# A change to a kernel

A Trainium2 kernel in Tile. Each change is traced through the code before it is run; then its result is given, and at the end why.

## The inputs

From the reference program:

~~~python
D_MODEL = 1024
BATCH = 1
SEQ = 1024
DEPTH = 1
CHUNK = 128
GM_GROUPS = 8
GM_WIDTH = 512
GM_GROUP_DIM = GM_WIDTH // GM_GROUPS
N_HEADS = 8
N_KV_HEADS = 2
HEAD_DIM = 64
Q_PER_KV = N_HEADS // N_KV_HEADS
Q_WIDTH = N_HEADS * HEAD_DIM
KV_WIDTH = N_KV_HEADS * HEAD_DIM
WINDOW = 128
BLOCK = 128
N_BRANCH = 2
D_FF = ((-(-8 * D_MODEL // 3) + 255) // 256) * 256
IN_WIDTH = 2 * GM_WIDTH + Q_WIDTH + 2 * KV_WIDTH + N_BRANCH * D_MODEL
N_MOD = 6
EPS = 1e-6
NEG_INF = -1e30
kernel_name = "hybrid_gmlp_swa_alibi_adaln_encoder"
_drawn_inputs = setup_inputs
def setup_inputs(seed: int = 0) -> dict:
    key = jax.random.key(seed)
    ks = jax.random.split(key, 20)
    f32 = jnp.float32
    def nrm(k, shape, scale):
        return jax.random.normal(k, shape, f32) * scale
    def gain(k, shape):
        return 1.0 + 0.02 * jax.random.normal(k, shape, f32)
    L, D = DEPTH, D_MODEL
    return {
        "x": nrm(ks[0], (BATCH, SEQ, D), 1.0),
        "c": nrm(ks[1], (BATCH, D), 1.0),
        "w_ada": nrm(ks[2], (L, D, N_MOD * D), 0.5 * D ** -0.5),
        "b_ada": nrm(ks[3], (L, N_MOD * D), 0.02),
        "norm1_g": gain(ks[4], (L, D)),
        "w_in": nrm(ks[5], (L, D, IN_WIDTH), D ** -0.5),
        "gm_v_g": gain(ks[6], (L, GM_WIDTH)),
        "gm_w_s": nrm(ks[7], (L, GM_GROUPS, CHUNK, CHUNK), CHUNK ** -0.5),
        "gm_b_s": gain(ks[8], (L, GM_GROUPS, CHUNK)),
        "q_norm_g": gain(ks[9], (L, HEAD_DIM)),
        "k_norm_g": gain(ks[10], (L, HEAD_DIM)),
        "attn_sink": nrm(ks[11], (L, N_HEADS), 0.5),
        "w_a": nrm(ks[12], (L, GM_WIDTH, D), GM_WIDTH ** -0.5),
        "w_b": nrm(ks[13], (L, Q_WIDTH, D), Q_WIDTH ** -0.5),
        "w_o": nrm(ks[14], (L, D, D), D ** -0.5),
        "norm2_g": gain(ks[15], (L, D)),
        "w_ffn_in": nrm(ks[16], (L, D, 2 * D_FF), D ** -0.5),
        "w_ffn_out": nrm(ks[17], (L, D_FF, D), D_FF ** -0.5),
    }
def setup_inputs(seed=0):
    import zlib
    import numpy as np
    out = dict(_drawn_inputs(seed))
    spreads = {}
    factors = {'b_ada': 2.792,
     'norm1_g': 8.0,
     'gm_v_g': 8.0,
     'gm_b_s': 8.0,
     'q_norm_g': 8.0,
     'k_norm_g': 8.0,
     'attn_sink': 8.0,
     'norm2_g': 8.0}
    for name, (base, spread) in spreads.items():
        noise = np.random.default_rng([zlib.crc32(name.encode()), seed]).standard_normal(out[name].shape)
        drawn = base * np.exp(spread * noise) if base else spread * noise
        out[name] = __import__('jax').numpy.asarray(drawn.astype(out[name].dtype))
    for name, factor in factors.items():
        out[name] = (out[name] * factor).astype(out[name].dtype)
    return out
~~~

## The kernel

This version passes the check below. Parts that the changes do not touch are left out, as marked.

~~~python
from contextlib import ExitStack
import concourse.bass as bass
import concourse.tile as tile
from concourse import mybir
from concourse.masks import make_identity
from concourse._compat import with_exitstack
F32 = mybir.dt.float32
F32R = mybir.dt.float32r
BF16 = mybir.dt.bfloat16
AF = mybir.ActivationFunctionType
ALU = mybir.AluOpType
AX = mybir.AxisListType
PSUM = bass.MemoryType.PSUM
P = 128
D = 1024
S = 1024
KT = D // P
HALF = 512
NT = HALF // P
NB = S // P
GW = 512
GROUPS = 8
HD = 64
NH = 8
NKV = 2
QPK = NH // NKV
DFF = 2816
NF = DFF // P
EPS = 1e-6
NEG = -1e30
UNIT = 1024
FA, FB, FC = 2, 1, 4
# ... lines 33 to 39 stand in the diff
    WAIT = {"V": 0.08, "A": 0.08, "T": 0.4, "G": 0.1, "load": 3.5, "pair": 4.8, "row": 4.6, "none": 0.0, "store": 4.0}
    def __init__(self):
        self.ops, self.last, self.users = [], {}, {}
    def add(self, eng, cost, fn, reads=(), writes=()):
        n = len(self.ops)
        deps = set()
        for r in reads:
            if r in self.last:
                deps.add(self.last[r])
        for w in writes:
            deps.update(self.users.get(w, ()))
            if w in self.last:
                deps.add(self.last[w])
        for r in reads:
            self.users.setdefault(r, []).append(n)
        for w in writes:
            self.last[w], self.users[w] = n, []
        self.ops.append((eng, self.COST[cost], fn, deps, self.WAIT.get(cost, self.WAIT.get(eng))))
    def order(self, free):
        n = len(self.ops)
        late = [1e9] * n
        t = 0.0
        for i, (eng, cost, *_) in enumerate(self.ops):
            if eng == "T":
                late[i] = t
                t += cost
        for i in reversed(range(n)):
            for j in self.ops[i][3]:
                late[j] = min(late[j], late[i] - self.ops[j][1] - self.ops[j][4])
        queues = {e: [i for i in range(n) if self.ops[i][0] == e] for e in "VATDG"}
        now = {e: free.get(e, 0.0) for e in queues}
        done, start = {}, {}
        while len(start) < n:
            best = None
            for e, q in queues.items():
                for i in q[:1] if e in "TD" else q:
# ... lines 76 to 92 left out
def kernel_body(
    ctx: ExitStack,
    tc: tile.TileContext,
    xA: bass.AP,
    xB: bass.AP,
    xT: bass.AP,
# ... lines 99 to 115 left out
):
# ... lines 117 to 129 left out
    V, A, G, T = (Engine(e) for e in (nc.vector, nc.scalar, nc.gpsimd, nc.tensor))
# ... lines 131 to 138 left out
    psum = ctx.enter_context(pool("psum", 4, space=PSUM))
# ... lines 140 to 144 left out
        return psum.tile([P, 512], F32, tag="mm", name=nm("mm"))
    def at_bank():
        return psum.tile([P, 512], F32, tag="at", name=nm("at"))
# ... lines 148 to 164 left out
    def load(dst, src):
        ins = nc.sync.dma_start(dst, src)
        if not manual[0]:
            tc.keep_in_program_order(ins)
# ... lines 169 to 179 left out
    def raw_unit(src, halves=False):
        r = wpool.tile([P, UNIT], F32, tag="raw", name=nm("raw"))
        if halves:
            load(r.rearrange("p (h c) -> p h c", h=2),
                 src.rearrange("(h a) (b c) -> (a b) h c", h=2, b=2))
        else:
            load(r, src)
# ... lines 187 to 192 left out
        (eng or V).tensor_tensor(l, r, h.bitcast(F32), op=ALU.subtract)
        return h, l
    def mm3(out, a, b, first, last):
        T.matmul(out, a[0], b[0], start=first, stop=False)
        T.matmul(out, a[0], b[1], start=False, stop=False)
        T.matmul(out, a[1], b[0], start=False, stop=last)
    ident = const.tile([P, P], F32, tag="ident", name="ident")
    make_identity(nc, ident)
    ones = const.tile([P, P], F32, tag="ones", name="ones")
    V.memset(ones, 1.0)
    zeros = const.tile([P, P], F32R, tag="zeros", name="zeros")
    V.tensor_scalar(zeros, ones, 0.0, None, op0=ALU.mult)
# ... lines 205 to 208 left out
    epsc = const.tile([P, 1], F32, tag="epsc", name="epsc")
    V.memset(epsc, EPS)
# ... lines 211 to 214 left out
    def load_cond():
        load(cc[:, :80], cols)
    def silu_rows():
        pcs = [at_bank() for _ in range(2)]
        for i in range(KT):
            T.transpose(pcs[i // 4][:, (i % 4) * P : (i % 4 + 1) * P],
# ... lines 221 to 233 left out
    def ada_dot(r, col, cast=None, then=None, dot=None):
        c1 = slice(col, col + 1)
        if dot is None:
            dot = acc_mod[:, c1]
            V.scalar_tensor_tensor(out=r, in0=r, scalar=1.0, in1=silu_c, op0=ALU.mult, op1=ALU.mult,
                                   accum_out=dot)
# ... lines 240 to 249 left out
        A.activation(mod[:, c1], dot, AF.Identity, bias=added[:, c1], scale=factor)
    def ada_pair(k):
        r = midt(F32, 2)
        if k > 3:
            load(r.rearrange("p a b -> p (a b)"), w_ada1[k])
        else:
            for i in range(2):
                load(r[:, i, :], blocks(w_ada1[k])[i])
        return r
    x1d = dram.tile([D, S], F32, tag="x1d", name="x1d")
    hd = dram.tile([2, D, HALF], F32, tag="hd", name="hd")
    cd = dram.tile([P, D], F32, tag="cd", name="cd")
    pd = dram.tile([2, KT, 2, P, HALF], F32, tag="pd", name="pd")
    md = dram.tile([2, PLAIN_GATES * P, HALF], F32, tag="md", name="md")
    NP = NF // 2
    wS = dram.tile([NP, P, 4 * HALF], F32, tag="wS", name="wS")
    tA = dram.tile([NP, P, 4 * HALF], F32, tag="tA", name="tA")
    tB = dram.tile([NP, P, 4 * HALF], F32, tag="tB", name="tB")
    sO = dram.tile([KT // 2, P, 4 * HALF], F32, tag="sO", name="sO")
    sF = dram.tile([READY, P, 4 * HALF], F32, tag="sF", name="sF")
    apool_ctx = ExitStack()
    apool = apool_ctx.enter_context(pool("apool"))
    attp = apool_ctx.enter_context(pool("attp", 6))
    silu_c = apool.tile([P, D], F32, tag="silu_c", name="silu_c")
    rows = apool.tile([P, GW + 2 * HD + NH], F32, tag="rows", name="rows")
    vgain, gq, gk = rows[:, :GW], rows[:, GW : GW + HD], rows[:, GW + HD : GW + 2 * HD]
    sinkb = rows[:, GW + 2 * HD :]
    gqk = apool.tile([P, HD], F32, tag="gqk", name="gqk")
    nsink = apool.tile([P, NH], F32, tag="nsink", name="nsink")
    bias = apool.tile([P, NH, 384], BF16, tag="bias", name="bias")
    def attention_constants():
        load(rows, rowv.partition_broadcast(P))
        tc.keep_in_program_order(V.scalar_tensor_tensor(
            out=gqk, in0=gq, scalar=HD ** -0.5, in1=gk, op0=ALU.mult, op1=ALU.mult))
        V.tensor_scalar(nsink, sinkb, -1.0, None, op0=ALU.mult)
    def bias_base():
        d0, d1 = tmp()[:, :384], tmp()[:, :384]
        G.iota(d0, pattern=[[1, 384]], base=-P, channel_multiplier=-1,
# ... lines 288 to 301 stand in the diff
    def keep_going(bank, one, zero, n):
        for _ in range(n):
            T.matmul(bank, zero, one.unsqueeze(1).to_broadcast([P, 4, P]), start=False, stop=False)
    def rstd(sums, n, r):
        ms = sm(5, "ms")
        V.tensor_scalar(ms[:, :n], sums, 1.0 / D, EPS, op0=ALU.mult, op1=ALU.add)
        G.tensor_tensor(r[:, :n], ms[:, :n], nhalf[:, :n], op=ALU.pow)
    def col_rstd(ss, n, r):
        pt = at_bank()
        for i in range(n):
            T.matmul(pt[:, i : i + 1], ss[:, i * P : (i + 1) * P], ones[:, 0:1], start=True, stop=True)
        rstd(pt[:, :n], n, r)
    def spread(r, n):
        bc = at_bank()
        for i in range(n):
            T.transpose(bc[:, i * P : (i + 1) * P], r[:, i : i + 1].to_broadcast([P, P]), ident)
        return bc[:, : n * P]
    def ss_tile():
        return small.tile([P, 640], F32, tag="ss", name=nm("ss"), bufs=1)
    rcol = [const.tile([P, 5], F32, tag=f"rcol{i}", name=f"rcol{i}") for i in range(4)]
    def sumsq(src, first, ss):
        if first:
            A.activation(ss, src, AF.Square)
        else:
            q = tmp()
            A.activation(q, src, AF.Square)
            V.tensor_tensor(ss, ss, q, op=ALU.add)
    def modulate(src, rb, k, sc, sh, hH, hL, dst):
        shift = mod[:, sh + k : sh + k + 1]
        V.scalar_tensor_tensor(out=dst, in0=src, scalar=mod[:, sc + k : sc + k + 1], in1=rb,
                               op0=ALU.mult, op1=ALU.mult)
        A.activation(hH, dst, AF.Identity, bias=shift)
        V.scalar_tensor_tensor(out=hL, in0=dst, scalar=shift, in1=hH.bitcast(F32),
                               op0=ALU.add, op1=ALU.subtract)
    def split(src, dh, dl, eng=None):
        A.copy(dh, src)
        (eng or V).tensor_tensor(dl, src, dh.bitcast(F32), op=ALU.subtract)
    def kv_norms(banks, n):
        ms = sm(10, "kms")
        i = 0
        for bk, w in banks:
            m = w // 256
            kk = tmp()[:, : 2 * P].rearrange("p (t c) -> p t c", c=P)
            A.activation(kk[:, :m, :], bk[:, :w].rearrange("p (t c) -> p t c", c=256)[:, :, :P],
                         AF.Square)
# ... lines 347 to 367 left out
    def k_transpose(i, kds):
        n = len(kds)
        pt = at_bank()
        for h in range(NKV):
            for a, kd in enumerate(kds):
                o = (h * n + a) * P
                T.transpose(pt[:, o : o + P], kd[:, h].rearrange("p a b -> p (a b)"), ident)
# ... lines 375 to 378 left out
    def q_norm(q):
        qq = tmp()
        A.activation(qq, q, AF.Square)
        ms = sm(NH, "qms")
        V.tensor_reduce(out=ms, in_=qq.rearrange("p (h d) -> p h d", d=HD), axis=AX.X, op=ALU.add)
        V.tensor_scalar(ms, ms, 1.0 / HD, EPS, op0=ALU.mult, op1=ALU.add)
        r = sm(NH, "qrs")
        G.tensor_tensor(r, ms, nhalf[:, :NH], op=ALU.pow)
        return r
    def q_mult(q, r):
        q3 = q.rearrange("p (h d) -> p h d", d=HD)
        V.tensor_tensor(q3, q3, r.unsqueeze(2).to_broadcast([P, NH, HD]), op=ALU.mult)
# ... lines 391 to 400 left out
    def q_transpose(qhls, qdst):
        for g, qhl in enumerate(qhls):
            pt = at_bank()
            for j in range(4):
                T.transpose(pt[:, j * P : (j + 1) * P].bitcast(F32R),
# ... lines 406 to 412 left out
    def scores(b, koff, kv, qs):
# ... lines 414 to 418 left out
        for j in range(QPK):
            h = kv * QPK + j
            ps = at_bank()
            T.matmul(ps[:, :n], qs[:, h, :], kbuf[:, 0, kv, kc], start=True, stop=False)
            T.matmul(ps[:, :n], qs[:, h, :], kbuf[:, 1, kv, kc], start=False, stop=True)
            lb = attp.tile([P, 384], F32, tag="lb", name=nm("lb"), bufs=8)[:, :n]
            V.tensor_tensor_reduce(
                out=lb, in0=ps[:, :n], in1=bias[:, h, c0 : c0 + n], op0=ALU.add,
                op1=ALU.min, scale=-1.0, scalar=nsink[:, h : h + 1], accum_out=nmx[:, j : j + 1],
# ... lines 428 to 430 left out
    def exps(lbs, nmx, es, kv):
        V.tensor_tensor(es, sinkb[:, kv * QPK : (kv + 1) * QPK], nmx, op=ALU.add)
        den = sm(QPK, "den")
        for j in range(QPK):
            act[0] = after(A.activation(lbs[j], lbs[j], AF.Exp, bias=nmx[:, j : j + 1], scale=-1.0,
                                        accum_out=den[:, j : j + 1]), act[0])
        act[0] = after(A.activation(es, es, AF.Exp), act[0])
        return den
    def normalise(lbs, es, den):
        V.tensor_tensor(den, den, es, op=ALU.add)
        V.reciprocal(den, den)
        for j in range(QPK):
            V.tensor_scalar(lbs[j], lbs[j], den[:, j : j + 1], None, op0=ALU.mult)
    def transposed(lbs):
        pts = []
        for c in range(0, lbs[0].shape[-1], P):
            pt = at_bank()
            for j in range(QPK):
                T.transpose(pt[:, j * P : (j + 1) * P], lbs[j][:, c : c + P], ident)
# ... lines 450 to 454 left out
    def values(b, koff, kv, pts, vts, i, oH, oL):
        lo = window(b, koff)[0]
        po = at_bank()
        for sb, pt in enumerate(pts):
            vt = vts[lo + sb]
            for e in range(2):
                T.matmul(po, vt[:, kv, :], pt[e], start=sb + e == 0,
# ... lines 462 to 477 left out
    def merged_sums(p):
        t = mid.tile([P, 2048], F32, tag="mid", name=nm("wo"))
        for i in range(2):
            load(t[:, i * UNIT : (i + 1) * UNIT], w_o[2 * p + i])
        a11, a12, a21, a22 = (t[:, i * HALF : (i + 1) * HALF] for i in range(4))
# ... lines 483 to 498 left out
    def ada_late(r, col, row):
        V.scalar_tensor_tensor(out=r, in0=r, scalar=1.0, in1=row, op0=ALU.mult, op1=ALU.mult,
                               accum_out=acc_mod[:, col : col + 1])
        if col % 4 == 3:
            b = slice(col - 3, col + 1)
            if col < SH2:
                V.scalar_tensor_tensor(out=mod[:, b], in0=acc_mod[:, b], scalar=0.5, in1=base[:, b],
                                       op0=ALU.mult, op1=ALU.add)
            elif SC2 <= col < GT2:
                V.tensor_tensor(mod[:, b], acc_mod[:, b], g2c[:, col - SC2 - 3 : col - SC2 + 1], op=ALU.mult)
                V.tensor_tensor(mod[:, b], mod[:, b], base[:, b], op=ALU.add)
            else:
                V.tensor_tensor(mod[:, b], acc_mod[:, b], bada[:, b], op=ALU.add)
    def ada_next(n, row=None):
        for i in range(n):
            col = ada_queue.pop(0)
            if row is None or i:
                r = raw_unit(w_ada2[col - GT1])
            else:
                r = fps[0].tile([P, UNIT], F32, tag="ru", name=nm("ru"))
                load(r, w_ada2[col - GT1])
            ada_late(r, col, silu_c if row is None else row)
    def ada_load():
        r = midt(F32, 2)
        for i in range(2):
            col = ada_queue.pop(0)
            load(r[:, i, :], w_ada2[col - GT1])
            ada_loaded.append((r[:, i, :], col))
    def halo_mod(xh, k):
        A.activation(xh[:, k, :], xh[:, k, :], AF.Identity, scale=mod[:, SC1 + k : SC1 + k + 1],
                     bias=mod[:, SH1 + k : SH1 + k + 1])
    def x_rows(hf, k):
        return xB[k * P : (k + 1) * P, :] if hf else xA[:, k * HALF : (k + 1) * HALF]
    def half(hf):
        base = hf * NT
        koff = 0 if hf == 0 else NT - 1
        if hf == 0:
            in_order[0] = True
# ... lines 537 to 543 stand in the diff
                     xA[:, k * HALF : (k + n) * HALF])
                if k == 2:
                    load_cond()
            hd_store = lambda q, f: f(
                hd[0, q * HALF : (q + 1) * HALF, :].rearrange("(a p) t -> p a t", p=P), xt2[q])
            r = ada_pair(0)
            wq0, wk0 = (wpool.tile([P, UNIT], F32, tag="raw", name=nm("raw")) for _ in range(2))
            r1 = midt(F32, 2)
            load(r1[:, 0, :], blocks(w_ada1[1])[0])
            wq_half, wk_half = (blocks(w[0]) for w in (w_q, w_kv))
            load(wq0[:, :512], wq_half[0])
            load(wk0[:, :512], wk_half[0])
            load(r1[:, 1, :], blocks(w_ada1[1])[1])
# ... lines 557 to 563 stand in the diff
            sqs = [midt(F32, 4) for _ in range(2)]
            sq = [sqs[k // 4][:, k % 4, :] for k in range(KT)]
            add = lambda i, j: V.tensor_tensor(sq[i], sq[i], sq[j], op=ALU.add)
            square = lambda k: A.activation(sq[k], xt[k], AF.Square)
            def square_dve(k):
                V.tensor_tensor(sq[k], xt[k], xt[k], op=ALU.mult)
            def column_sums(q, last=False):
                for i in range(NT):
                    T.matmul(total[:, i * P : (i + 1) * P], q[:, i * P : (i + 1) * P], ones,
                             start=False, stop=last and i == NT - 1)
            square(0)
            square(1)
            add(0, 1)
            square(2)
            A.activation(silu_col, ccol, AF.Silu)
            cond = silu_rows()
            column_sums(sq[0])
            square(3)
            ada_base(V)
            add(2, 3)
            column_sums(sq[2])
            square_dve(5)
            square(4)
            add(4, 5)
            column_sums(sq[4])
            square(6)
            square_dve(7)
            silu_cond(cond)
            add(6, 7)
            column_sums(sq[6], True)
            root = sm(5, "ms")
            A.activation(root[:, :NT], total.rearrange("p (a b) -> p a b", b=P)[:, :, 0], AF.Sqrt, scale=1.0 / D, bias=epsc)
            wq, wk = ([wpool.tile([P, UNIT], F32R, tag=x, name=nm(x)) for x in ("wh", "wl")]
                      for _ in range(2))
            ada_dot(r[:, 0, :], SC1)
            V.reciprocal(rcol[0][:, :NT], root[:, :NT])
# ... lines 600 to 605 left out
            for i in range(NT):
                T.transpose(rp[:, i * P : (i + 1) * P], rcol[0][:, i : i + 1].to_broadcast([P, P]), ident)
            tot4 = at_bank()
            dot1 = tot4[:, 2 * P : 3 * P]
            for i in range(KT):
                T.matmul(dot1, r1[:, 0, i * P : (i + 1) * P], silu_col[:, i : i + 1].to_broadcast([P, P]),
# ... lines 612 to 616 left out
            in_order[0] = True
        nkv = NT + 1 - 2 * hf
        qps = [mm_bank() for _ in range(NT)]
        late = []
        if hf == 1:
            kbk = [at_bank() for _ in range(3)]
            kps = [kbk[t][:, :256] for t in range(nkv)]
        for k in range(KT):
            if hf == 0:
                x = xt[k]
                sh = mod[:, SH1 + k : SH1 + k + 1]
                if k < KT - 1:
                    r = ada_pair(k + 1) if k else r1
                V.scalar_tensor_tensor(
                    out=x, in0=x, scalar=mod[:, SC1 + k : SC1 + k + 1],
                    in1=rb if k else rp, op0=ALU.mult, op1=ALU.mult)
                A.activation(hH[k // 4][:, k % 4, :], x, AF.Identity, bias=sh)
                def low_part(w, w0, cs):
                    V.tensor_tensor(w[1][:, cs], w0[:, cs], w[0][:, cs].bitcast(F32), op=ALU.subtract)
                if k == 0:
                    first_cols, last_cols = slice(0, 512), slice(512, UNIT)
                    V.tensor_copy(wq[0][:, first_cols], wq0[:, first_cols])
                    low_part(wq, wq0, first_cols)
                    A.copy(wk[0][:, first_cols], wk0[:, first_cols])
                elif k == 1:
                    low_part(wk, wk0, first_cols)
                    low_part(wq, wq0, last_cols)
                elif k == 2:
                    low_part(wk, wk0, last_cols)
                if k:
                    for w, w0 in lows:
                        low_part(w, w0, slice(0, UNIT))
                lows = []
                if k == 0:
                    rb = ss_tile()[:, :HALF]
# ... lines 652 to 661 stand in the diff
                    for a in range(b.start, b.stop):
                        halo_mod(xh, a)
                    A.copy(hl4[:, b, :], xh[:, b, :])
                def halo_low(b):
                    V.tensor_tensor(hl4[:, b.start + KT : b.stop + KT, :], xh[:, b, :],
                                    hl4[:, b, :].bitcast(F32), op=ALU.subtract)
                def halo_products(b, wk):
                    for a in range(b.start, b.stop):
                        o = (a % 4) * 256
                        mm3(kps[NT], (hl4[:, a, :], hl4[:, KT + a, :]),
# ... lines 672 to 693 stand in the diff
                if k == 0:
                    A.copy(wq[0][:, last_cols], wq0[:, last_cols])
                elif k == 1:
# ... lines 697 to 706 stand in the diff
                        wk = w_next
                    else:
                        wq_next = w_next
                if k == KT - 2:
                    load(cd, silu_c)
                if k == KT - 1:
                    hd_store(0, load)
            elif k == 0:
                wq, wk = early.pop(0), early.pop(0)
            if hf == 1:
                if k in (0, 2, 4):
                    wq_raw = raw_unit(w_q[k // 2 + 1])
                if k == 2:
                    wk_raw = raw_unit(w_kv[1])
                if k == 4:
                    wk = unit(None, V, wk_raw)
                if k in (1, 3, 5):
                    wq_next = unit(None, V, wq_raw)
                for _ in range((0, 3, 3, 2, 2, 2, 2, 2)[k]):
                    ada_late(*ada_loaded.pop(0), silu_c)
                if k < 7:
                    ada_load()
            sts = [(hH[k // 4][:, k % 4, t * P : (t + 1) * P], hL[k // 4][:, k % 4, t * P : (t + 1) * P])
                   for t in range(NT)]
            ksts = sts if hf == 0 else sts[1:]
            oq, ok = (k % 2) * 512, (k % 4) * 256
            q_parts = [(qps[t], sts[t], wq, oq, 512, True, True) for t in range(NT)]
            k_parts = [(kps[t], ksts[t], wk, ok, 256, hf == 1, hf == 1 or t % 2)
                       for t in range(len(ksts))]
            for group in ((q_parts, k_parts) if hf == 1 and k == 4 else (q_parts + k_parts,)):
                if hf == 0:
                    if k == 4:
                        passes, late = [(e, q_parts) for e in range(3)], [(e, k_parts) for e in range(3)]
                    elif k == 0:
                        passes, late = [(0, group), (2, group), (1, q_parts)], [(1, k_parts)]
                    else:
                        passes, late = [(0, q_parts)] + late + [(0, k_parts), (1, group), (2, group)], []
                elif k == 0:
                    passes = [(e, part) for part in (q_parts[:3], q_parts[3:], k_parts) for e in (None, 2)]
# ... lines 746 to 765 stand in the diff
        if hf == 0:
            attention_constants()
            hd_store(1, ordered_store)
        vts = {}
        if hf == 1:
            G.tensor_copy(kbuf[:, :, :, 0 : 2 * P], kbuf[:, :, :, 3 * P : 5 * P].bitcast(F32))
            vts[0], vts[1] = halo_v[3], halo_v[4]
        qs = [midt(F32R, 16), midt(F32R, 16)]
        wvs = [unit(w_v[0], V)]
        in_order[0] = True
        qraw = midt(F32, 4)
# ... lines 777 to 788 stand in the diff
            for t in range(NT):
                cols = slice(t * P, (t + 1) * P)
                mm3(vps[t], (hH[k // 4][:, k % 4, cols], hL[k // 4][:, k % 4, cols]),
                     (wv[0][:, o : o + 512], wv[1][:, o : o + 512]), k == 0, k == KT - 1)
        srcs = [w_u[k] for k in range(4)] + [w_gb[0], w_ga[0], w_gb[1], w_ga[1], w_s]
        srcs += [w_ab[0], w_ab[1]]
        units = []
        ups = []
        gates0 = []
        due = [0]
        def prepare(eng=G):
            if srcs:
                units.append(unit(srcs.pop(0), eng))
        def begin_unit():
            r = raw_unit(srcs.pop(0))
            h, l = (wpool.tile([P, UNIT], F32R, tag=x, name=nm(x)) for x in ("wh", "wl"))
            A.copy(h, r)
            units.append((h, l))
            return lambda: V.tensor_tensor(l, r, h.bitcast(F32), op=ALU.subtract)
        def prepare_due():
            for _ in range(due[0]):
                prepare()
            due[0] = 0
        def gate_part(wg, pg, ks):
            for k in ks:
                kc = slice(k * P, (k + 1) * P)
                mm3(pg, (wg[0][:, kc], wg[1][:, kc]),
                    (hH[k // 4][:, k % 4, :], hL[k // 4][:, k % 4, :]), k == 0, k == KT - 1)
        def gate(wg):
            pg = mm_bank()
            gate_part(wg, pg, range(KT))
            return pg
        def u_filler(k, ts):
            wu = units[k // 2]
            if not ups:
                ups.extend(mm_bank() for _ in range(NT))
            o = (k % 2) * 512
            for t in ts:
                cols = slice(t * P, (t + 1) * P)
                mm3(ups[t], (hH[k // 4][:, k % 4, cols], hL[k // 4][:, k % 4, cols]),
                     (wu[0][:, o : o + 512], wu[1][:, o : o + 512]), k == 0, k == KT - 1)
            if k == KT - 1:
                for t in ts:
                    A.copy(ut[:, t, :], ups[t])
            if k % 2 and ts[-1] == NT - 1:
                due[0] += 1
        def gate_filler(i, ks):
            if ks[0] == 0:
                gates0.append(mm_bank())
            gate_part(units[4 + i], gates0[i], ks)
            if ks[-1] == KT - 1 and i < 2:
                due[0] += 1
        fillers = [(u_filler, k, (t, t + 1)) for k in range(KT) for t in (0, 2)]
        fillers += [(gate_filler, i, (k, k + 1)) for i in range(4) for k in range(0, KT, 2)]
        def fill(n):
            for _ in range(n):
                if fillers:
                    f = fillers.pop(0)
# ... lines 847 to 854 stand in the diff
        if hf == 0:
            halo_v.update(vts)
        v_product(1)
        wvs.append(unit(w_v[2], V))
        qr += [q_norm(qraw[:, t, :]) for t in range(2, NT)]
        kdt = mid.tile([P, 2048], F32, tag="mid", name=nm("kd")).rearrange(
            "p (t h a d) -> p t h a d", h=NKV, a=2, d=HD)
        scale_k = lambda ts: [k_scale(kraw[t], kr[:, 2 * t : 2 * t + 2], kdt[:, t]) for t in ts]
        turn_k = lambda t, n: k_transpose(t + 2 * hf, [kdt[:, i] for i in range(t, t + n)])
        scale_k((0, 1))
        v_product(2)
        q_mult(qraw[:, 0, :], qr[0])
        v_product(3)
        q0 = q_split(qraw[:, 0, :])
        turn_k(0, 2)
        scale_k(range(2, nkv))
        wvs.append(unit(w_v[3], V))
        q_mult(qraw[:, 1, :], qr[1])
        v_product(4)
        vH = midt(F32R, GROUPS)
        vL = midt(F32R, GROUPS)
        ut = midt(F32, NT)
        oH = midt(F32R, 4)
        oL = midt(F32R, 4)
        gH = midt(F32R, 4)
        gL = midt(F32R, 4)
        def q_step(s):
            i, kv = work[s]
            return scores(base + i, koff, kv, qs[i // 2][:, (i % 2) * 8 : (i % 2) * 8 + 8, :])
        work = [(i, kv) for i in range(NT) for kv in range(NKV)]
        nw = len(work)
        for t in range(NT):
            if t == NT - 1:
                den = exps(*sc, work[0][1])
                end_unit = begin_unit()
            q_transpose(q0, qs[t // 2][:, (t % 2) * 8 : (t % 2) * 8 + 8, :])
            if t < NT - 1:
# ... lines 892 to 894 left out
                if t == NT - 2:
                    A.activation(sm(QPK, "es"), ones[:, :QPK], AF.Exp)
                    sc = q_step(0)
                v_product(5 + t)
# ... lines 899 to 915 left out
        for s in range(nw):
# ... lines 917 to 921 left out
            if hf == 0:
# ... lines 923 to 926 left out
                if 0 < s <= NT:
                    row = raw_unit(xT[(s - 1) * P : s * P, :])
                    A.activation(row, row, AF.Square, accum_out=ssn[:, s - 1 : s])
# ... lines 930 to 938 left out
            if s == nw - 1:
                for vg in vgs:
                    act[0] = after(A.activation(vg, vg, AF.Gelu_apprx_tanh), act[0])
                for t, vg in enumerate(vgs[:3]):
                    V.tensor_tensor_reduce(
                        out=stream("hs"), in0=vg, in1=vg, op0=ALU.mult, op1=ALU.add,
                        scale=1.0, scalar=0.0, accum_out=vr[:, t : t + 1])
# ... lines 946 to 948 left out
            if s == nw - 1:
                A.activation(stream("hs"), vgs[3], AF.Square, accum_out=vr[:, 3:])
# ... lines 951 to 960 left out
        for t, vg in enumerate(vgs):
            cs = slice(t * HD, (t + 1) * HD)
            v3 = vg.rearrange("p (g d) -> p g d", d=HD)
            A.activation(vH[:, :, cs], v3, AF.Identity, scale=vr[:, t : t + 1])
# ... lines 965 to 989 left out
        def gate_act(pg):
            sg = tmp()
            A.activation(sg, pg, AF.Tanh, scale=0.5)
# ... lines 993 to 995 left out
        for ct in range(4):
            pt = at_bank()
            for t in range(NT):
                T.transpose(pt[:, t * P : (t + 1) * P], ut[:, t, ct * P : (ct + 1) * P], ident)
# ... lines 1000 to 1005 left out
        for d in range(KT):
# ... lines 1007 to 1024 left out
            if hf == 1 and d < 3:
                for t, h, q in (tokens_raw[:2], tokens_raw[2:3], tokens_raw[3:])[d]:
                    load(t, hd[h, q * HALF : (q + 1) * HALF, :].rearrange("(a p) t -> p a t", p=P))
            wab = wabs[d]
            ms = []
            for j, (o, br) in enumerate(((512, (oH, oL)), (0, (gH, gL)))):
# ... lines 1031 to 1035 left out
                if hf == 0 and (d, j) == (5, 0):
                    rb = spread(rcol[1], NT)
# ... lines 1038 to 1058 left out
            if d < 4:
                if d == 0:
                    rstd(ssn[:, :NT], NT, rcol[1])
                    xs = [midt(F32, 4), midt(F32, 4)]
                    for q in range(2):
                        load(xs[q], xB[q * HALF : (q + 1) * HALF, :].rearrange("(a p) t -> p a t", p=P))
            if d == 4:
                h_next.extend([[hid(), hid()], [hid(), hid()]])
# ... lines 1067 to 1076 left out
    Q = HALF
# ... lines 1078 to 1080 left out
        V.tensor_tensor(l, src, h.bitcast(F32), op=ALU.subtract)
# ... lines 1082 to 1094 left out
    def tokens_begin():
        x0, x1, m0, m1 = (midt(F32, 4) for _ in range(4))
        tokens_raw.extend(((m0, 1, 0), (x0, 0, 0), (x1, 0, 1), (m1, 1, 1)))
# ... lines 1098 to 1106 left out
        def t2_sum(k):
# ... lines 1108 to 1110 left out
            A.activation(b22h[:, k, :], x1[:, k, :], AF.Identity, bias=shift(k + 4))
# ... lines 1112 to 1179 left out
    def multiply(w, part, t, o, first):
        for k in range(4):
# ... lines 1182 to 1184 left out
            for j, (p, q) in enumerate(((h, x), (h, y), (l, x))):
                T.matmul(o, p, q, start=first and k + j == 0, stop=k == 3 and j == 2,
                         skip_group_check=True)
    def gate_products(hH, hL):
# ... lines 1189 to 1191 left out
        def load_p(d):
            out = {}
            if d < KT:
                for hf in (0, 1):
                    for g in (0, 1):
                        t = out[hf, g] = stream("xs" if hf else "hs")
                        load(t, pd[hf, d, g])
# ... lines 1199 to 1202 left out
        tokens.extend(tokens_late)
# ... lines 1204 to 1207 left out
        def ready_load(f):
            t = mid.tile([P, 2048], F32, tag="mid", name=nm("rf"))
            for i, w in enumerate((w_gate, w_up)):
                load(t[:, i * UNIT : (i + 1) * UNIT], w[f])
            ready.append(t)
        def ready_sum(f, n):
            t = ready[f]
            a11, a12, a21, a22 = (t[:, i * HALF : (i + 1) * HALF] for i in range(4))
            out, a, b = ((a22, a21, a22), (a21, a11, a21), (a11, a22, a11), (a12, a11, a12))[n]
            V.tensor_tensor(out, a, b, op=ALU.add)
            if n == 3:
                for i, q in enumerate((a11, a22, a12, a21)):
                    store(sF[f][:, i * HALF : (i + 1) * HALF], q)
# ... lines 1221 to 1226 left out
        for d in GD:
            banks = {}
            for i, (u, part, t, b, first) in enumerate(STEPS):
# ... lines 1230 to 1294 left out
                if i == 1:
                    V.tensor_tensor(s, bank, s, op=ALU.add)
                    A.activation(s, s, AF.Tanh, scale=0.5)
                elif i == 4:
                    V.tensor_tensor(c22, bank, c22, op=ALU.add)
                    A.activation(c22, c22, AF.Tanh, scale=-0.5)
# ... lines 1301 to 1303 left out
                elif i == 5:
                    V.tensor_tensor(v, bank, v, op=ALU.add)
                    A.activation(v, v, AF.Tanh, scale=0.5)
                    if d == KT - 1:
                        t1_low(1)
                elif i == 6:
                    c21 = tmp()
                    A.activation(c21, bank, AF.Tanh, scale=-0.5)
# ... lines 1312 to 1318 left out
    def out_products(merged):
# ... lines 1320 to 1332 left out
        add = plan.add
# ... lines 1334 to 1340 left out
            add("V", "v512", lambda: V.tensor_tensor(t[1][:, k, :], src[:, k, :],
                                                     t[0][:, k, :].bitcast(F32), op=ALU.subtract),
                [f"{sname}{k}", f"{name}h{k}"], [f"{name}l{k}"])
# ... lines 1344 to 1363 left out
        def fetch(key, parts):
            r = f"raw{count['raw'] % 3}"
            count["raw"] += 1
            def go():
                tiles[key] = wpool.tile([P, UNIT], F32, tag="raw", name=nm("raw"))
                for cs, src in parts:
                    load(tiles[key][:, cs], src)
            add("D", "load" if len(parts) == 1 else "pair", go, [], [r])
            return r
        def make(key, parts, to=None):
# ... lines 1374 to 1383 left out
            add("V", "v1024", lambda: split_low(tiles[key], *units[key]), [r, w + "h"], [w + "l"])
            names[key] = w
        names, fetched = {}, {}
        lo_, hi_, all_ = slice(0, HALF), slice(HALF, UNIT), slice(0, UNIT)
        def need(kind, p):
            if kind == "0":
                make((kind, p), [(all_, w_o[2 * p])])
            elif kind == "B":
                make((kind, p), [(cs, w_o[2 * (p + i) + 1][:, HALF:]) for i, cs in enumerate((lo_, hi_))])
            else:
                i = "AC".index(kind)
                make((kind, p), [(cs, sO[p][:, (2 * j + i) * HALF : (2 * j + i + 1) * HALF])
# ... lines 1396 to 1403 left out
        def product(p, name):
# ... lines 1405 to 1413 left out
            add("T", "mm", go, [w + "h", w + "l"] + [f"{t}{x}{k}" for x in "hl" for k in KS],
                ["b" + str(p) if b == "b" else "a" + str(p)])
        def accumulate(get, tn, p, b, sc, d, through=False):
            bank = f"{'b' if b == 'b' else 'a'}{p}"
            if through:
# ... lines 1419 to 1421 left out
                def copy():
                    tiles[key] = tmp()
                    A.activation(tiles[key], banks[p, b], AF.Identity, scale=sc[:, d : d + 1])
# ... lines 1425 to 1437 left out
        def square(get, tn, hf, d):
            if hf not in seen:
                seen.add(hf)
                def go():
                    sq[hf] = ss_tile()[:, :HALF]
                    A.activation(sq[hf], get(), AF.Square)
                add("A", "a512", go, [tn], ["ss"])
            else:
# ... lines 1446 to 1448 left out
                def go():
                    tiles[key] = tmp()
                    A.activation(tiles[key], get(), AF.Square)
                add("A", "a512", go, [tn], [q])
                add("V", "v512", lambda: V.tensor_tensor(sq[hf], sq[hf], tiles[key], op=ALU.add),
                    [q], ["ss"])
            add("G", "store", lambda: store(x1d[d * P : (d + 1) * P, hf * HALF : (hf + 1) * HALF], get()),
# ... lines 1456 to 1459 left out
        for p in range(NPAIR):
            add("D", "load", lambda p=p: load(c11[p], x_rows(0, 2 * p)), [], [f"c{p}"])
# ... lines 1462 to 1475 left out
        def new_rows(hf, q, old):
# ... lines 1477 to 1480 left out
            add("D", "none", go, [], [f"{old}{k}" for k in KS] + [f"{'gh'[hf]}{d}" for d in range(4 * q, 4 * q + 4)])
            for d in range(4 * q, 4 * q + 4):
                if hf or d % 2:
                    add("D", "row", lambda d=d: load(row(hf, d), x_rows(hf, d)), [], [rn(hf, d)])
        def even_rows(q):
            for d in (4 * q, 4 * q + 2):
                add("D", "row", lambda d=d: load(row(0, d), x1d[d * P : (d + 1) * P, :HALF]),
# ... lines 1488 to 1496 left out
        for n, (p, name) in enumerate(second):
# ... lines 1498 to 1506 left out
            elif n == 7:
                add("D", "none", new_firsts, [], [f"T2{x}{k}" for x in "hl" for k in KS]
# ... lines 1509 to 1526 left out
        def col_sums():
            norm["pt"] = at_bank()
            for i in range(NT):
                T.matmul(norm["pt"][:, i : i + 1], sq[0][:, i * P : (i + 1) * P], ones[:, 0:1],
                         start=True, stop=True)
        def root_ms():
            norm["ms"] = sm(5, "ms")
            V.tensor_scalar(norm["ms"][:, :NT], norm["pt"][:, :NT], 1.0 / D, EPS, op0=ALU.mult, op1=ALU.add)
        def root():
            G.tensor_tensor(rcol[2][:, :NT], norm["ms"][:, :NT], nhalf[:, :NT], op=ALU.pow)
        def spread_out():
            norm["rb"] = spread(rcol[2], NT)
# ... lines 1539 to 1545 left out
        def norm_high(k):
            x, hi, _, shift = second_norm(k)
            A.activation(hi, x, AF.Identity, bias=shift)
# ... lines 1549 to 1553 left out
        for n, (p, name) in enumerate(third):
            product(p, name)
            if n == 0:
                add("T", "few", col_sums, ["ss"], ["pt"])
                add("V", "small", root_ms, ["pt"], ["ms"])
                add("G", "pow", root, ["ms"], ["rcol"])
            elif n == 1:
                add("T", "few", spread_out, ["rcol"], ["rb"])
# ... lines 1562 to 1575 left out
        for q in range(2):
            add("T", "mm", None, [f"h{x}{k}" for x in "hl" for k in range(4 * q, 4 * q + 4)]
                + [names["g", 0] + x for x in "hl"], [])
        add("T", "few", None, ["ss"], [])
        plan.run({"V": 4.9, "A": 3.6, "T": 0.0})
        sums.extend((sq[0], sq[1]))
        early.extend(units[k, i] for k in "fg" for i in range(2))
# ... lines 1583 to 1714 left out
        V.tensor_tensor(out, a, b, op=ALU.add)
# ... lines 1716 to 1721 left out
        V.scalar_tensor_tensor(out=x[:, k, :], in0=x[:, k, :], scalar=mod[:, SC2 + col : SC2 + col + 1],
                               in1=rb, op0=ALU.mult, op1=ALU.mult)
# ... lines 1724 to 1728 left out
    def t2_sum(k):
        V.scalar_tensor_tensor(out=X0[:, k, :], in0=X1[:, k, :], scalar=SHA(k + 4),
                               in1=X0[:, k, :], op0=ALU.add, op1=ALU.add)
        A.activation(T2[0][:, k, :], X0[:, k, :], AF.Identity, scale=-1.0)
    def t2_low(k):
        V.scalar_tensor_tensor(out=T2[1][:, k, :], in0=X0[:, k, :], scalar=-1.0,
                               in1=T2[0][:, k, :].bitcast(F32), op0=ALU.mult, op1=ALU.subtract)
    def t34_sum(q, k):
        m = h2m[q][:, k, :]
        V.scalar_tensor_tensor(out=m, in0=X0[:, k, :], scalar=SHA(k + 4 * q), in1=m,
                               op0=ALU.subtract, op1=ALU.subtract)
# ... lines 1740 to 1742 left out
        V.scalar_tensor_tensor(out=t[1][:, k, :], in0=X1[:, k, :], scalar=SHA(k + 4),
                               in1=t[0][:, k, :].bitcast(F32), op0=ALU.add, op1=ALU.subtract)
    def b22_high(k):
        A.activation(BLK["B22"][0][:, k, :], X1[:, k, :], AF.Identity, bias=SHA(k + 4))
# ... lines 1747 to 1781 left out
    def prepare(to, n=99):
# ... lines 1783 to 1821 left out
    with tc.manual_schedule():
# ... lines 1823 to 1835 left out
        col_rstd(sums[1], NT, rcol[3])
# ... lines 1837 to 1841 left out
        rb = spread(rcol[3], NT)
# ... lines 1843 to 1856 left out
        for f, i in steps:
# ... lines 1858 to 1886 left out
            if f >= EARLY:
# ... lines 1888 to 1890 left out
                if e < NP and p == 5:
                    later.extend(lambda e=e, p=p: out_sums(e, p) for p in range(4))
# ... lines 1893 to 1903 left out
        def load_acc(q, hf):
            acc[q][hf] = midt(F32, 4)
            pool_dma(acc[q][hf], x1d[q * HALF : (q + 1) * HALF, hf * HALF : (hf + 1) * HALF]
                .rearrange("(a p) t -> p a t", p=P))
        def load_first_acc(d):
            if d == 0:
                acc[0][0] = midt(F32, 4)
            dma(acc[0][0][:, d, :], x1d[d * P : (d + 1) * P, :HALF])
        def put(q, hf, d, cs=slice(0, Q)):
            (dma if (q, hf) == (0, 1) else pool_dma)(
                outT[(4 * q + d) * P : (4 * q + d + 1) * P, hf * HALF + cs.start : hf * HALF + cs.stop],
# ... lines 1915 to 1954 left out
        def step_mm(n, d, cs=slice(0, Q), out=None):
# ... lines 1956 to 1961 left out
            for j, (p, q) in enumerate(((0, 0), (0, 1), (1, 0))):
                T.matmul(o[:, cs], w[p][:, ds], w[q][:, ts], start=opens and j == 0,
# ... lines 1964 to 2008 left out
def _layout(inputs):
# ... lines 2010 to 2016 left out
    def col(v):
        return v.reshape(-1, 128).T
    a = {k: np.asarray(v) for k, v in inputs.items()}
    x = a["x"][0]
    xt = x.T
# ... lines 2022 to 2024 left out
    ada = a["w_ada"][0].T.reshape(6, 8, 128, 1024)
# ... lines 2026 to 2035 left out
    out = {
        "xA": np.concatenate([xt[:, t].reshape(8, 128, -1).transpose(1, 0, 2).reshape(128, -1)
                              for t in (slice(0, 512), slice(512, 640))], axis=1),
        "xB": xt[:, 512:],
        "xT": x[512:],
        "cols": np.concatenate([col(a["b_ada"][0]), col(a["norm1_g"][0]), col(a["norm2_g"][0]),
                                a["gm_b_s"][0].T, col(a["c"][0])], axis=1),
# ... lines 2043 to 2060 left out
def kernel(**inputs):
# ... lines 2062 to 2076 left out
    return _np.ascontiguousarray(got.T)[None]
~~~

## The check

Each version is built for the chip and then run in the instruction-level simulator with its race detector on. The run must end, and the outputs must be finite and agree with the reference within bounds. A version can fail by a data race, a semaphore race, a deadlock, NaN or inf, wrong values, a read of memory that it has not written, or a refusal by the build. The simulator fills memory that was never written with NaN and refuses most reads of bytes that still belong to an earlier tile. Tile gives a tile its slot at its first write; tiles of one tag take their slots in the order in which the code first writes them, while other ready work may be reordered; a deadlock over slots is found when the kernel is built. The race detector takes semaphore waits and drains, with what follows from them, as order. Queue order serves between TensorE's matmuls and transposes, except in the row-tile case below; on another engine it does not order a compute instruction's write after an earlier compute instruction's read, whatever the distance. It also counts as data races, when nothing orders them, two engines on one PSUM bank and 32-partition quadrant, reads included; two matmuls from different row tiles of one tiling mode into one bank and quadrant; and two Pool instructions in which different Q7 cores both read or both write the same 16 partitions, the cores being counted from each operand's start partition. A wait on an engine's compute instruction covers its earlier compute instructions. Most reads of SBUF or PSUM bytes last written under another tensor's name are refused, padding included.

## Change 1, to the kernel above

~~~diff
--- before.py
+++ after.py
@@ -33,7 +33,8 @@
 PLAIN_GATES = 2
 READY = 2
 ZEROS = (9, 1)
-BIAS = 4
+BIAS = 2
+FAR = 1e33
 class Plan:
     COST = {"v512": 0.6, "v1024": 1.14, "p512": 0.66, "a512": 0.52, "a1024": 0.95, "small": 0.2,
             "load": 0.4, "pair": 0.8, "row": 0.4, "none": 0.0, "store": 0.6, "mm": 2.72, "few": 0.45, "pow": 1.5}
@@ -288,14 +289,16 @@
                allow_small_or_imprecise_dtypes=True)
         V.tensor_scalar(d1, d0, -1.0, None, op0=ALU.mult)
         V.tensor_tensor(d0, d0, d1, op=ALU.max)
-        V.tensor_scalar(d1, d0, float(P), NEG, op0=ALU.is_gt, op1=ALU.mult)
-        return d0, d1
-    def build_bias(d0, d1, heads):
-        for h in heads:
-            V.scalar_tensor_tensor(
-                out=bias[:, h, :], in0=d0, scalar=-(2.0 ** -(h + 1)), in1=d1, op0=ALU.mult,
-                op1=ALU.add,
-            )
+        V.tensor_scalar(d1, d0, float(P), FAR, op0=ALU.is_gt, op1=ALU.mult)
+        V.tensor_tensor(d0, d0, d1, op=ALU.add)
+        return d0
+    def build_bias(dist):
+        for h in range(NH):
+            slope = -(2.0 ** -(h + 1))
+            if h < BIAS:
+                A.mul(bias[:, h, :], dist, slope)
+            else:
+                V.tensor_scalar(bias[:, h, :], dist, slope, None, op0=ALU.mult)
     kbuf = apool.tile([P, 2, NKV, 5 * P], F32R, tag="kbuf", name="kbuf")
     def open_bank(bank, one, zero):
         T.matmul(bank, zero, one.unsqueeze(1).to_broadcast([P, 4, P]), start=True, stop=False)
@@ -537,7 +540,7 @@
             xt2 = [midt(F32, 4) for _ in range(2)]
             xt = [xt2[k // 4][:, k % 4, :] for k in range(KT)]
             halo = midt(F32, 16)
-            xh, qh = halo[:, :KT, :], halo[:, KT:, :]
+            xh, rows_h = halo[:, :KT, :], halo[:, KT:, :].rearrange("p a b -> p (a b)")
             hl4 = midt(F32R, 16)
             for k, n in ((0, 2), (2, 2), (4, 2), (6, 1), (7, 1)):
                 load(xt2[k // 4][:, k % 4 : k % 4 + n, :].rearrange("p a b -> p (a b)"),
@@ -557,7 +560,7 @@
             load(wq0[:, 512:], wq_half[1])
             base_bias = bias_base()
             A.activation(sm(QPK, "es"), ones[:, :QPK], AF.Silu)
-            build_bias(*base_bias, range(BIAS))
+            build_bias(base_bias)
             total = at_bank()
             open_bank(total, zeros, zeros)
             keep_going(total, zeros, zeros, ZEROS[0])
@@ -652,10 +655,6 @@
                     A.copy(rb, rp)
                     kbk.append(at_bank())
                     kps = [kbk[t // 2][:, (t % 2) * 256 : (t % 2 + 1) * 256] for t in range(nkv)]
-                elif k == 2:
-                    A.activation(qh, xh, AF.Square)
-                elif k == 3:
-                    A.activation(root[:, NT:], tot4[:, 0:1], AF.Sqrt, scale=1.0 / D, bias=epsc)
                 def halo_four(b):
                     V.tensor_tensor(xh[:, b, :], xh[:, b, :],
                                     tot4[:, P : 2 * P].unsqueeze(1).to_broadcast([P, 4, P]), op=ALU.mult)
@@ -672,22 +671,21 @@
                             [w[:, o : o + 256] for w in wk], a == 0, a == KT - 1)
                 fours = slice(0, 4), slice(4, 8)
                 if k == KT // 2:
+                    wk_halo = wk
+                elif k == KT - 2:
+                    load(rows_h, xT[:P, :])
+                    load(xh.rearrange("p a b -> p (a b)"), xA[:, KT * HALF :])
+                elif k == KT - 1:
                     halo_four(fours[0])
-                    wk_halo = wk
-                elif k == KT - 1:
-                    halo_four(fours[1])
                 src = w_kv[1] if k == 4 else w_q[(k + 1) // 2] if k % 2 and k < KT - 1 else None
                 if src is not None:
                     raw = raw_unit(src)
                     w_next = [wpool.tile([P, UNIT], F32R, tag=x, name=nm(x)) for x in ("wh", "wl")]
                 if k == 1:
                     load(wk0[:, 512:], wk_half[1])
-                    load(xh.rearrange("p a b -> p (a b)"), xA[:, KT * HALF :])
                 cast = (w_next[0], raw) if src is not None else None
                 if k < KT - 1:
                     ada_dot(r[:, 0, :], SC1 + k + 1, cast, dot=None if k else dot1[:, :1])
-                if k == 3:
-                    V.reciprocal(rcol[0][:, NT:], root[:, NT:])
                 V.scalar_tensor_tensor(out=hL[k // 4][:, k % 4, :], in0=x, scalar=sh,
                                        in1=hH[k // 4][:, k % 4, :].bitcast(F32),
                                        op0=ALU.add, op1=ALU.subtract)
@@ -697,10 +695,13 @@
                     A.copy(wk[0][:, last_cols], wk0[:, last_cols])
                 if k < KT - 1:
                     ada_dot(r[:, 1, :], SH1 + k + 1)
-                if k == KT - 1:
-                    build_bias(*base_bias, range(BIAS, NH))
-                if k in (KT // 2, KT - 1):
-                    halo_low(fours[k == KT - 1])
+                if k == KT - 2:
+                    A.activation(rows_h, rows_h, AF.Square, accum_out=root[:, NT:])
+                    A.activation(root[:, NT:], root[:, NT:], AF.Sqrt, scale=1.0 / D, bias=epsc)
+                    V.reciprocal(rcol[0][:, NT:], root[:, NT:])
+                elif k == KT - 1:
+                    halo_low(fours[0])
+                    halo_four(fours[1])
                 if src is not None:
                     lows.append((w_next, raw))
                     if k == 4:
@@ -746,20 +747,15 @@
                 else:
                     passes = ((None, group), (2, group))
                 for p, (e, part) in enumerate(passes):
-                    if (hf, k, p) == (0, 2, 1):
-                        for a in range(KT):
-                            T.matmul(tot4[:, 0:1], qh[:, a, :], ones[:, 0:1], start=a == 0, stop=a == KT - 1)
-                    elif (hf, k, p) == (0, 3, len(passes) - 1):
+                    if (hf, k, p) == (0, KT - 2, len(passes) - 1):
                         T.transpose(tot4[:, P : 2 * P], rcol[0][:, NT:].to_broadcast([P, P]), ident)
                     for ps, st, w, o, n, first, last in part:
                         for e1 in ((0, 1) if e is None else (e,)):
                             T.matmul(ps, st[e1 // 2], w[e1 % 2][:, o : o + n],
                                      start=k + e1 == 0 and first,
                                      stop=bool(k == KT - 1 and e1 == 2 and last))
-            if hf == 0 and k == KT // 2:
+            if hf == 0 and k == KT - 1:
                 halo_products(fours[0], wk_halo)
-            if hf == 0 and k == KT - 1:
-                halo_products(fours[1], wk)
             if k % 2 == 1 and k < KT - 1:
                 wq = wq_next
         in_order[0] = False
@@ -777,12 +773,14 @@
         for t in range(NT):
             (V.tensor_copy if t % 2 else A.copy)(qraw[:, t, :], qps[t])
         kraw, banks = [], []
-        for b in range(3):
+        def copy_k(b):
             w = 512 if hf == 0 and b < 2 else 256
             r = attp.tile([P, 512], F32, tag="pt", name=nm("kraw"), bufs=6)
             (V.tensor_copy if b % 2 else A.copy)(r[:, :w], kbk[b][:, :w])
             banks.append((r, w))
-            kraw += [r[:, i : i + 256] for i in range(0, w, 256)]
+            kraw.extend(r[:, i : i + 256] for i in range(0, w, 256))
+        for b in range(2 + hf):
+            copy_k(b)
         def v_product(k):
             wv = wvs[k // 2]
             o = (k % 2) * 512
@@ -847,8 +845,13 @@
                     f[0](*f[1:])
         vps = [mm_bank() for _ in range(NT)]
         wvs.append(unit(w_v[1], V))
+        if hf == 0:
+            halo_low(fours[1])
+        v_product(0)
+        if hf == 0:
+            halo_products(fours[1], wk)
+            copy_k(2)
         kr = kv_norms(banks, nkv)
-        v_product(0)
         qr = [q_norm(qraw[:, t, :]) for t in range(2)]
         for t in range(nkv):
             vts[t + 2 * hf] = v_tile(kraw[t][:, P : 2 * P])
~~~

### Trace

1. Hunks in order.
 - Constants: `BIAS` goes from 4 to 2 and `FAR = 1e33` is new.
 - `bias_base` returns one tile (`d0`). `build_bias` writes all eight heads of `bias` (BF16), two on A and six on V.
 - `rows_h` replaces `qh` as a flat view of the upper half of `halo`.
 - The call to `build_bias` now covers all heads before the loop.
 - The k==2 Square and k==3 Sqrt are removed.
 - Halo loads move from k==1 to k==6, plus a new load `rows_h` from `xT[:P, :]`. `halo_four` and `halo_low` move later, and `wk_halo` stays captured at k==4.
 - The sum of squares comes from `accum_out` into `root[:, NT:]`.
 - The eight `tot4[:, 0:1]` matmuls are removed. The transpose into `tot4[:, P : 2 * P]` moves to k==6, and the halo products move to the end of k==7 and behind `v_product(0)`.
 - `copy_k` becomes a closure. `kbk[2]` of half 0 is copied late, and `kv_norms` follows.

2. Bias values. Is the mask still a mask? Inside the window `d0 > 128` is 0, so d1 = 0 and `d0 + d1` is the exact distance. Outside it is 1e33. Head 0 gives -5e32 and head 7 gives -2^-8 * 1e33 = -3.9e30. Both fit BF16 and fp32. In `scores`, the negated sum is about 3.9e30, the `min` against `nsink` ignores it, and `Exp` with scale -1 yields 0. No infinity arises. In-window values round to BF16 from the same product as before.

3. Operands of `A.mul(bias[:, h, :], dist, slope)`: an SBUF source, an SBUF BF16 output and a constant, which ScalarE supports. The `Engine` wrapper's body is left out, but `A.copy` and `A.activation` go through it. The `d0`/`d1` tmp slots are now freed earlier than before, so that ring gets looser.

4. Is `rows_h` the right data? `halo` is [P, 16, 128], so `halo[:, KT:, :]` flattens to [P, 1024], contiguous. `_layout` gives `"xT": x[512:]`, so `xT[:P, :]` is tokens 512 to 639, one per partition, 1024 features. `xA[:, KT * HALF :]` holds tokens 512:640 transposed, the same tokens. The row sum of squares is thus per token on partitions, the same [P, 1] orientation that the matmul with `ones[:, 0:1]` produced. Scale 1/D and `epsc` are unchanged.

5. Who writes each byte before it is read? `accum_out=root[:, NT:]` writes column 4, the Sqrt rewrites it on A, and `V.reciprocal(rcol[0][:, NT:], root[:, NT:])` reads it. All are at k==6 in program order, and Tile supplies the waits, same engine included. The transpose comes in the same iteration. Half 0, k=6 has passes (0,q), then an empty `late` (k=5 set it to []), (0,k), (1,·), (2,·). `len(passes) - 1` is 3 and is reached once, after the reciprocal was traced.

6. `root` is the `sm(5, "ms")` tile, now held from before the loop to k==6. The next printed "ms" request of five columns is in `rstd` or later, so no ring user stands inside the loop.

7. `tot4`. Does removing the start matmuls lose an opened bank? The fp32 transpose overwrites 128 columns and nothing accumulates in `tot4[:, 0:1]` any more. `dot1` in columns 256 to 383 was read at k==0 through `dot1[:, :1]`, six iterations before. First reader of columns 128 to 255: `halo_four(fours[0])` at k==7, after the transpose. The second is `halo_four(fours[1])`, also k==7.

8. "at" banks: four slots. In the loop `kbk[0]`, `kbk[1]` and `tot4` are live. `kbk[2]` gets its slot at its first write, now the end of k==7, so four at most. After the loop `copy_k(0)` and `copy_k(1)` free two, and no `at_bank()` is requested before `copy_k(2)`. The first later one is in `k_transpose`. There is no cycle there.

9. The accumulation of `kps[NT]` = `kbk[2][:, :256]`: start at a==0 in `fours[0]`, stop at a==7 in `fours[1]`. Between them PE runs `v_product(0)`, which opens four "mm" banks. The PSUM rule clears bits only in the written bank, and `kbk[2]` has no other region in use. The partial sum survives.

10. Weights. At k==4 `wk_halo = wk` runs before `wk = w_next` further down the same iteration, so it holds columns for a = 0..3 with o = 0, 256, 512, 768. `fours[1]` uses the later `wk`, a%4 the same; its low part was finished at k==5.

11. Lifetime of that first wk pair, tags "wh"/"wl": its last read moves from k==4 to k==7. Allocations are wq, wk, w_q[1] at k=1, w_q[2] at k=3, w_kv[1] at k=4, w_q[3] at k=5. Can the sixth wait on a reader behind itself? Slots come from a free pool, so it can take any released one: the first is free after k=1, the third after k=3. Live together at k=5 are 2, 4, 5, 6: four. The pool's count is in left-out lines. With three slots the sixth would wait for number 4's readers, the k=5 matmuls. Those need hH of k=5, traced earlier on A, and hL on V, which uses `sh` from k=4, so on the printed lines that wait need not close a loop. The cast's engine is left out. After the loop `wk`, w_v[0] and w_v[1] are three.

12. The "mid" tiles. `halo` and `hl4` now survive past `qraw`. In the old order k==5 held both, two `xt2` and an `ada_pair` tile, five at least. At `qraw` the live ones are `halo`, `hl4`, `xt2` halves draining through stores, and `qraw`: five again. `qs` is first written in `q_transpose` and `kdt` in `scale_k`, both after the final halo product. Moving the first write of `halo` from k==1 to k==6 only lightens the early part.

13. Queue cycles. At k==6 the A Square waits for the `rows_h` load, issued on sync earlier in that iteration after the r loads; those wait only on older releases. After the loop V does `halo_low(fours[1])`, whose inputs come from `halo_four(fours[1])`. PE does `v_product(0)`, needing `qraw` copies and `unit(w_v[0])`, then `halo_products`. A then does `copy_k(2)`. Every arrow points back.

14. Python scope. `kraw += ` inside a function would make a local; the change uses `kraw.extend`. `halo_low`, `halo_products` and `fours` are bound in half 0 and used only under `if hf == 0`; `wk` is bound in both halves. Half 0: `copy_k` for 0, 1 (w=512), then 2 (w=256), giving five kraw entries = nkv. Half 1: `range(2 + hf)` = 3, w=256, three usable entries. `kv_norms(banks, nkv)` and `v_tile(kraw[t])` come after the last copy.

15. `mod` for the halo: `halo_mod` up to a=7 needs columns that `ada_dot` set at k==6, and it runs at k==7. `halo_four` scales each four once, with no double multiply.

16. Weighing: values, banks and scopes all agree. The riskiest new access is the late read of `wk_halo` at k==7, closed by the free-pool slots and, with three slots, by a wait that on the printed lines need not close a loop, though the pool size is not printed. The forecast is that the version passes. The residual risk is a slot deadlock.

Verdict before the run: it passes the check (chance of passing: 82 in 100).

### Result

The version passed the check. It also gave the right result on a Trainium2 chip.

## Why change 1 passed

A near version read memory that it had not written, or went out of bounds:

~~~text
RuntimeError: Attempt to read data for psum tensor at_25_239 (id: 7) accessed memory that's potentially conflicting with
  - at_12_161 (line 148, id: 1)
~~~

From that version to this one:

~~~diff
--- before.py
+++ after.py
@@ -748,5 +748,5 @@
                     passes = ((None, group), (2, group))
                 for p, (e, part) in enumerate(passes):
-                    if (hf, k, p) == (0, KT - 1, 0):
+                    if (hf, k, p) == (0, KT - 2, len(passes) - 1):
                         T.transpose(tot4[:, P : 2 * P], rcol[0][:, NT:].to_broadcast([P, P]), ident)
                     for ps, st, w, o, n, first, last in part:
~~~

The fragile place is `tot4[:, P : 2 * P]`. `halo_four` reads those columns as its per-token factor. Its first call, `halo_four(fours[0])`, stands in the body of k == 7, ahead of that iteration's `for p, (e, part) in enumerate(passes)`. The only write of those columns is `T.transpose(tot4[:, P : 2 * P], rcol[0][:, NT:]...)`, placed inside that loop.

The passing version guards it with `(0, KT - 2, len(passes) - 1)`. At k == 6 there are four passes, so the transpose is issued before the last one, p == 3. That is after `V.reciprocal(rcol[0][:, NT:], root[:, NT:])` in the same iteration and before both `halo_four` calls at k == 7.

The near version differs only in the guard `(0, KT - 1, 0)`, so both k == 7 reads come before the write in code order. Tile orders accesses by the traced code, so such a read has no earlier write of those columns to wait for. The bank still held an earlier tile's bytes there: the message reports a read of `at_25_239`, likely `tot4`, conflicting with `at_12_161`. The `dot1` matmuls write only columns 256 to 383, so they do not cover 128 to 255.

The deciding rule, that most reads of bytes still belonging to an earlier tile are refused, comes from the check's text and the message.

The trace in hindsight. The forecast was right. Step 7 decided it: it names `halo_four(fours[0])` at k==7 as first reader of columns 128 to 255, "after the transpose"; step 5 supplies the pass count of four and index 3. Step 16 ranked `wk_halo` as riskiest, while the near version broke on the access that step 7 had closed. The pass settles the open doubt of step 11, the unprinted pool size behind "wh" and "wl": no slot deadlock arose. It likewise settles step 12 for "mid" and step 3 for the unprinted `Engine` wrapper. Steps 3, 11 and 12 rested in part on left-out lines. The chip result was reported separately and was also right.

To carry over. When a producer and its readers are both moved within an unrolled loop under Tile, place each by iteration and by position inside the body, and check that the write of exactly those PSUM columns is traced before the first read; a write later in the same iteration is too late.
